# A three-layer network of attention, gated recurrent, stick-breaking and pooling mixers

A Trainium2 kernel in Tile, and a series of changes to it. Each change is traced through the code, then its result is given.

The layers first build a program of groups, generators and small jobs, and `run` then walks it in order. From the third on, weight chunks are loaded by GPSIMD DMAs into "wh" tiles. ScalarE and an accumulating DMA leave the low part in "wl", so a weight product is a sum of fp32r matmuls, in most cases into the four "mm" PSUM banks. VectorE and ScalarE evacuate the banks into rotating SBUF tags "e", "s" and "r", while generators such as `attention` and `mlstm` are stepped between groups on the "q" banks. Semaphores and slots come from the framework: a tile takes its slot at its first write and gives it up after its last accessor.

## The inputs

The reference program's inputs, by name, type and shape:

~~~text
x: float32 [1, 512, 1024]
p: float32 [1, 1, 512, 256]
ln1: float32 [1, 1024]
w_in: float32 [1, 1024, 9744]
w_a2: float32 [1, 16, 512]
b_a: float32 [1, 512]
gla_gn: float32 [1, 1024]
w_o_gla: float32 [1, 1024, 1024]
w_o_attn: float32 [1, 512, 1024]
w_out: float32 [1, 1024, 1024]
ln2: float32 [1, 1024]
w_mlp1: float32 [1, 1024, 4096]
w_mlp2: float32 [1, 4096, 1024]
ln3: float32 [1, 1024]
w_pp: float32 [1, 256, 1024]
w_pg: float32 [1, 1024, 1024]
rel_bias: float32 [32, 12]
ln_f: float32 [1024]
pre_norm_g_2: float32 [2, 1024]
post_norm_g_2: float32 [2, 1024]
w_in_ab_2: float32 [1, 1024, 9224]
conv_qk_2: float32 [1, 4, 2048]
bias_i_2: float32 [1, 4]
bias_f_2: float32 [1, 4]
head_norm_g_2: float32 [1, 1024]
w_out_ab_2: float32 [1, 2048, 1024]
w_in_c_2: float32 [1, 1024, 4096]
pool_w_2: float32 [1, 4, 512, 512]
pool_scale_2: float32 [1, 2048]
w_out_c_2: float32 [1, 2048, 1024]
~~~

## The kernel

This version passes the check below. Parts that the changes do not touch are left out, as marked.

~~~python
import math
from collections import deque
from contextlib import ExitStack
import numpy as np
import concourse.bass as bass
import concourse.tile as tile
from concourse import mybir
from concourse._compat import with_exitstack
F32 = mybir.dt.float32
F32R = mybir.dt.float32r
I32 = mybir.dt.int32
AF = mybir.ActivationFunctionType
ALU = mybir.AluOpType
P = 128
T = 512
D = 1024
KT = D // P
EPS = 1e-6
NEG = -1e30
EXPLN = "natural_log_exp_and_others"
A_Q, A_K, A_V, A_R, A_HA, A_ATT, A_GATE = 0, 512, 1024, 2048, 3072, 3088, 7696
B_QA, B_KA, B_VA, B_OA, B_ZA, B_IA, B_FA, B_QB, B_KB, B_VB, B_ZB = (
    0, 1024, 2048, 3072, 4096, 5120, 5124, 5128, 6152, 7176, 8200)
D_FF = 4096
C_W = 2048
POOL_WINDOWS = (2, 4, 8, 16)
VEC_SPEC = [("ln1", 8), ("ln2", 8), ("ln3", 8), ("ln_f", 8), ("pre_norm_g_2", 16),
            ("post_norm_g_2", 16), ("gla_gn", 8), ("b_a", 4), ("head_norm_g_2", 8),
            ("pool_scale_2", 16), ("conv_qk_2", 64)]
VOFF = {}
_o = 0
for _n, _w in VEC_SPEC:
    VOFF[_n] = _o
    _o += _w
NVEC = _o
WIDE = ((512, 0), (384, 128), (256, 256), (256, 256))
PLACE = ((0, 0), (1, 0), (2, 0), (2, 256))
BANKN = (512, 384, 512)
ALL = slice(0, T)
HALVES = (slice(0, T // 2), slice(T // 2, T))
SLOTS = {'e': 44, 's': 16, 'r': 16}
KIND = {"attention": "s", "gla": "r", "stick": "s", "mlstm": "r", "ml_out": "r", "ml_gates": "r"}
TAIL = 2
ROUNDS = "a0 z0 a1 a2 z1 a3 z2 z3"
BANKS = 2
NCONST = P + 64 + P
PAD = 88
POOLSQ = 1
PIECES = slice(0, 256), slice(256, 512), slice(512, 1024)
HEAD = [("x", 0), ("w", 0), ("x", 1), ("w", 1), ("w", 2)] + [("x", k) for k in range(2, KT)]
LAG = {'attention': (2, 5, 2), 'gla': (2, 3, 1, 2, 4), 'ml_gates': (5,), 'mlstm': (4, 0, 2), 'ml_out': (1, 0), 'stick': (0, 3, 3)}
QBANKS, PER_SLOT = 4, 2
HL_BUFS, LEAD = 5, 1
BIASW = (383, 255, 255)
N_ONEHOT = sum(BIASW)
def zs(t):
    return t.rearrange("p (i z) -> p z i", z=4)
class Net:
    def __init__(self, ctx, tc, io):
        self.tc, self.nc, self.io = tc, tc.nc, io
        self.sb = ctx.enter_context(tc.tile_pool(name="sb", bufs=1))
        self.ps = ctx.enter_context(tc.tile_pool(name="ps", bufs=1, space=bass.MemoryType.PSUM))
        self.dr = ctx.enter_context(tc.tile_pool(name="dr", bufs=1, space=bass.MemoryType.DRAM))
        self.n = 0
        self.blocks = []
        self.prog = []
        self.side = deque()
        self.jobs = deque()
        self.raw, self.hl = {}, {}
        self.nd = self.ns = 0
        self.taps = {}
        self.kind = "e"
    def _nm(self):
        self.n += 1
        return f"t{self.n}"
    def S(self, n=T, dt=F32, p=P, kind=None):
        k = kind or self.kind
        return self.sb.tile([p, n], dt, name=self._nm(), tag=k, bufs=SLOTS[k])
    def M(self, n=16, p=P):
        return self.sb.tile([p, n], F32, name=self._nm(), tag="m", bufs=24)
    def C(self, shape, dt=F32):
        nm = "c" + self._nm()
        return self.sb.tile(shape, dt, name=nm, tag=nm, bufs=1)
    def MM(self):
        return self.ps.tile([P, T], F32, name=self._nm(), tag="mm", bufs=4)
    def Q(self):
        return self.ps.tile([P, T], F32, name=self._nm(), tag="q", bufs=4)
    def tap(self, name, ap):
        if name in self.io:
            self.nc.sync.dma_start(self.io[name], ap)
    pin = False
    def pinned(self, ins):
        return self.tc.keep_in_program_order(ins) if self.pin else ins
    def act(self, out, in_, func, **kw):
        self.pinned(self.nc.scalar.activation(out, in_, func, **kw))
    def log1pexp(self, outs, ins, bias=0.0):
        last = None
        for o, x in zip(outs, ins):
            last = self.nc.scalar.activation(o, x, AF.Abs, bias=bias)
        with self.tc.issue_after(last.ins):
            last = self.nc.scalar.preload_act_table_set(EXPLN)
        with self.tc.issue_after(last.ins):
            for o in outs:
                last = self.nc.scalar.activation(o, o, AF.Exp, scale=-1.0)
        with self.tc.issue_after(last.ins):
            for o in outs:
                self.act(o, o, AF.Ln, bias=1.0)
    def tt(self, out, a, b, op):
        self.pinned(self.nc.vector.tensor_tensor(out, a, b, op=op))
    def mul(self, out, a, b):
        self.tt(out, a, b, ALU.mult)
    def add(self, out, a, b):
        self.tt(out, a, b, ALU.add)
    def sub(self, out, a, b):
        self.tt(out, a, b, ALU.subtract)
    def stt(self, out, a, s, b, op0=ALU.mult, op1=ALU.mult):
        self.pinned(self.nc.vector.scalar_tensor_tensor(out, a, s, b, op0=op0, op1=op1))
    def ts(self, out, a, s1, op0, s2=None, op1=None):
        if op1 is None:
            self.nc.vector.tensor_scalar(out, a, s1, None, op0=op0)
        else:
            self.nc.vector.tensor_scalar(out, a, s1, s2, op0=op0, op1=op1)
    def mm(self, out, lhsT, rhs, start, stop):
        self.nc.tensor.matmul(out, lhsT, rhs, start=start, stop=stop, skip_group_check=True)
    def vec(self, name, j):
        o = VOFF[name] + j
        return self.vecs[:, o:o + 1]
    def split(self, x, kind=None):
        h, l = (self.S(dt=F32R, p=x.shape[0], kind=kind) for _ in range(2))
        self.act(h, x, AF.Copy)
        self.sub(l, x, h.bitcast(F32))
        return h, l
    def split_n(self, x, n):
        h = self.S(dt=F32R)
        l = self.S(dt=F32R) if 2 * n > T else h[:, n:]
        self.act(h[:, 0:n], x[:, 0:n], AF.Copy)
        self.sub(l[:, 0:n], x[:, 0:n], h[:, 0:n].bitcast(F32))
        return h[:, 0:n], l[:, 0:n]
    def cols(self, pair, lo, n):
        return pair[0][:, lo:lo + n], pair[1][:, lo:lo + n]
    def at(self, tiles, j):
        b, lo = PLACE[j]
        return tiles[b][:, lo:lo + WIDE[j][0]]
    def at2(self, pairs, j):
        b, lo = PLACE[j]
        return self.cols(pairs[b], lo, WIDE[j][0])
    def causal(self, t, j, op):
        base = WIDE[j][1] - j * P
        n = P - base
        self.nc.gpsimd.affine_select(t[:, 0:n], t[:, 0:n], pattern=[[1, n]], compare_op=op, fill=0.0,
                                     base=base, channel_multiplier=-1)
    def split_scaled(self, x, g, pair=None, sl=ALL):
        h, l = pair or (self.S(dt=F32R), self.S(dt=F32R))
        self.act(h[:, sl], x[:, sl], AF.Copy, scale=g)
        self.stt(l[:, sl], x[:, sl], g, h[:, sl].bitcast(F32), ALU.mult, ALU.subtract)
        return h, l
    def load_chunk(self, j):
        while self.nd <= min(j, len(self.units) - 1):
            h, l = (self.sb.tile([P, 1024], F32R, name=self._nm(), tag=t, bufs=HL_BUFS) for t in ("wh", "wl"))
            self.nc.gpsimd.dma_start(h, self.io["wstream"][self.nd])
            self.hl[self.nd] = h, l
            self.nd += 1
    def split_chunk(self, j):
        while self.ns <= min(j, len(self.units) - 1):
            self.load_chunk(self.ns)
            h, l = self.hl[self.ns]
            self.act(l, h.bitcast(F32), AF.Copy, scale=-1.0)
            self.nc.gpsimd.dma_start(l, self.io["wstream"][self.ns], accum_op=ALU.add)
            self.ns += 1
            self.load_chunk(self.ns - 1 + LEAD)
    def load(self, dst, src):
        self.tc.keep_in_program_order(self.nc.sync.dma_start(dst, src))
    def unit(self, blocks, emit, evac=None, pre=None, byhalf=False):
        return {"blocks": blocks, "emit": emit, "evac": evac, "pre": pre, "byhalf": byhalf}
    def group(self, *units, joint=8, halves=False):
        self.prog.append(("units", units, (joint, halves)))
    def go(self, gen):
        self.prog.append(("go", gen, None))
    def wait(self):
        self.prog.append(("wait", None, None))
    def do(self, fn):
        self.prog.append(("do", fn, None))
    def use(self, n, slots):
        self.held.append([self.slot + slots, n])
    def take(self, n):
        e = [1 << 30, n]
        self.held.append(e)
        return e
    def give(self, e, slots):
        e[0] = self.slot + slots
    def step(self, e):
        self.kind = KIND[e["gen"].__name__]
        try:
            y = next(e["gen"])
        except StopIteration:
            self.side.remove(e)
            return
        finally:
            self.kind = "e"
        e["at"], e["need"] = self.slot + y[0], y[1]
        e["if"] = y[2] if len(y) > 2 else None
    def pump(self):
        self.slot += 1
        done = 0
        for e in list(self.side):
            busy = sum(n for t, n in self.held if t > self.slot)
            if e["at"] <= self.slot and busy + e["need"] <= QBANKS and (e["if"] is None or e["if"]()):
                self.step(e)
                done += 1
                if done == PER_SLOT:
                    break
        self.held = [h for h in self.held if h[0] > self.slot]
    def run(self):
        self.units = [u for kind, us, _ in self.prog if kind == "units" for u in us]
        self.slot, self.held, self.side = 0, [], []
        i = 0
        for kind, x, how in self.prog:
            if kind == "go":
                e = {"gen": x}
                self.side.append(e)
                self.step(e)
            elif kind == "wait":
                while self.side:
                    self.pump()
            elif kind == "do":
                x()
            else:
                m = len(x)
                self.split_chunk(i + HL_BUFS - 2)
                self.load_chunk(i + HL_BUFS - 1)
                for _ in range(m):
                    self.pump()
                    if self.jobs:
                        self.jobs.popleft()()
                joint, halves = how
                hl = [self.hl.pop(i + q) for q in range(m)]
                for sl in HALVES if halves else (ALL,):
                    lists = [u["emit"](*hl[q], *((sl,) if halves else ())) for q, u in enumerate(x)]
                    for k in range(max(len(l) for l in lists)):
                        for l in lists[:joint]:
                            if k < len(l):
                                for f in l[k]:
                                    f()
                    for l in lists[joint:]:
                        for fs in l:
                            for f in fs:
                                f()
                    for u in x:
                        if u["byhalf"] and u["evac"]:
                            u["evac"](sl)
                for u in x:
                    if u["pre"]:
                        u["pre"]()
                for u in x:
                    if not u["byhalf"] and u["evac"]:
                        u["evac"]()
                i += m
    def fm(self, wname, lead, col, xs, evac, k0=0, hold=None, first=True, last=True, pre=None, byhalf=False):
        st = hold if hold is not None else {}
        def emit(h, l, sl=ALL):
            fresh = first and (sl.start == 0 or byhalf > 1)
            if fresh:
                st["ps"] = self.MM()
            ps = st["ps"][:, sl]
            out = []
            for k in range(8):
                xh, xl = (t[:, sl] for t in xs[k0 + k])
                wh, wl = h[:, k * P:(k + 1) * P], l[:, k * P:(k + 1) * P]
                s, e = fresh and k == 0, last and k == 7
                out.append([
                    lambda ps=ps, a=wh, b=xh, s=s: self.mm(ps, a, b, s, False),
                    lambda ps=ps, a=wh, b=xl: self.mm(ps, a, b, False, False),
                    lambda ps=ps, a=wl, b=xh, e=e: self.mm(ps, a, b, False, e)])
            return out
        ev = (lambda *sl: evac(st["ps"], *sl)) if last else None
        blocks = [(wname, lead, (k0 + k) * P, col, P) for k in range(8)]
        return self.unit(blocks, emit, ev, pre, byhalf)
    def narrow(self, name, xs, evac, pre=None, bank=None):
        st = {}
        def emit(h, l, sl=ALL):
            if sl.start == 0:
                st["ps"] = (bank or self.MM)()
                hv, lv = (t.rearrange("p (k c) -> p k c", c=P)[:, :, 64:] for t in (h, l))
                self.nc.gpsimd.tensor_copy(hv, lv)
            ps = st["ps"][:, sl]
            out = []
            for k in range(8):
                xh, xl = (t[:, sl] for t in xs[k])
                w, s = h[:, k * P:(k + 1) * P], k == 0 and sl.start == 0
                out.append([
                    lambda a=w, b=xh, s=s: self.mm(ps, a, b, s, False),
                    lambda a=w, b=xl, e=k == 7: self.mm(ps, a, b, False, e)])
            return out
        def both(out, r):
            n = out.shape[0]
            t = self.S(p=n)
            self.mul(out, st["ps"][0:n, :], r[0:n, :])
            self.mul(t, st["ps"][64:64 + n, :], r[64:64 + n, :])
            self.add(out, out, t)
        return self.unit([(name, 0, k * P, 0, P) for k in range(8)], emit, lambda: evac(both), pre)
    def fm_multi(self, wname, lead, col, nt, nk, xs, evac, k0=0, bank=None):
        st = {}
        def emit(h, l):
            st["ps"] = [(bank or self.MM)() for _ in range(nt)]
            out = []
            for n in range(nt):
                ps = st["ps"][n]
                for k in range(nk):
                    o = (n * nk + k) * P
                    xh, xl = xs[k0 + k]
                    wh, wl = h[:, o:o + P], l[:, o:o + P]
                    s, e = k == 0, k == nk - 1
                    out.append([
                        lambda ps=ps, a=wh, b=xh, s=s: self.mm(ps, a, b, s, False),
                        lambda ps=ps, a=wh, b=xl: self.mm(ps, a, b, False, False),
                        lambda ps=ps, a=wl, b=xh, e=e: self.mm(ps, a, b, False, e)])
            return out
        def ev():
            for n in range(nt):
                evac(n, st["ps"][n])
        blocks = [(wname, lead, (k0 + k) * P, col + n * P, P) for n in range(nt) for k in range(nk)]
        return self.unit(blocks, emit, ev)
    def tok(self, pieces, xs, z, evac, nk=8):
        st, fs = {}, {}
        parts = nk // 2
        def sel(x, j):
            if z:
                return x.rearrange("p (i z) -> p z i", z=4)[:, j]
            return x[:, j * P:(j + 1) * P]
        def mk(part):
            def emit(h, l):
                if part == 0:
                    st["ps"] = [self.MM() for _ in range(4)]
                for k in range(2):
                    xh, xl = xs[part * 2 + k]
                    w = slice(k * T, (k + 1) * T)
                    for j in range(4):
                        s = part == 0 and k == 0
                        e = part == parts - 1 and k == 1
                        fs[part, k, j] = lambda o=st["ps"][j], a=(sel(xh, j), sel(xl, j)), b=(h[:, w], l[:, w]), s=s, e=e: (
                            self.mm3(o, a, b, s, e))
                if part < parts - TAIL:
                    return [[fs[part, k, j] for j in range(4)] for k in range(2)]
                if part < parts - 1:
                    return [[]]
                return [[fs[p, k, j] for p in range(parts - TAIL, parts) for k in range(2)]
                        + [lambda j=j: evac(j, st["ps"][j])] for j in range(4)]
            return emit
        us = []
        for part in range(parts):
            b = [(name, lead, (part * 2 + k) * P, col, n) for k in range(2) for name, lead, col, n in pieces]
            us.append(self.unit(b, mk(part)))
        for u in us[:parts - TAIL]:
            self.group(u)
        self.group(*us[parts - TAIL:])
    def mm3(self, out, a, b, start, stop):
        (ah, al), (bh, bl) = a, b
        self.mm(out, ah, bh, start, False)
        self.mm(out, ah, bl, False, stop and al is None)
        if al is not None:
            self.mm(out, al, bh, False, stop)
    def rnorm(self, pair, n):
        ps = self.Q()
        self.mm3(ps, (self.onesr, None), pair, True, True)
        r = self.S()
        self.rsq(r, ps, n)
        return r
    def sums(self, ps, col, accs, js=range(4), first=True):
        for j in js:
            for i, a in enumerate(accs):
                self.mm(ps[:, col + j:col + j + 1], a[:, j * P:(j + 1) * P], self.ones[:, 0:1],
                        first and j == js[0] and i == 0, i == len(accs) - 1)
    def rsq(self, out, in_, n):
        self.act(out, in_, AF.Sqrt, scale=1.0 / n, bias=self.eps)
        self.nc.vector.reciprocal(out, out)
    def rtoken(self, accs, n, out, js=range(4)):
        ps = self.Q()
        self.sums(ps, 0, accs, js)
        c = slice(js[0], js[-1] + 1)
        self.rsq(out[:, c], ps[:, c], n)
    def rspread(self, r, js=range(4)):
        ps = self.Q()
        for j in js:
            self.mm(ps[:, j * P:(j + 1) * P], r[:, j:j + 1].broadcast_to((P, P)), self.ident, j == js[0], True)
        return ps
    def spread(self, r):
        t = self.S()
        self.act(t, self.rspread(r), AF.Copy)
        return t
    def accum(self, st, key, sq, last):
        if key not in st:
            st[key] = sq
        elif last:
            self.add(st[key], st[key], sq)
        else:
            self.nc.gpsimd.tensor_tensor(st[key], st[key], sq, op=ALU.add)
    def silu_psum(self, ps, r):
        z = self.S()
        self.mul(z, ps, r)
        self.act(z, z, AF.Silu)
        return z
    def piece(self, j, k):
        s = PIECES[k]
        return self.raw[j][s.start // T][:, s.start % T:s.start % T + s.stop - s.start]
    def setup(self):
        nc, io = self.nc, self.io
        self.eps = self.C([P, 1])
        nc.vector.memset(self.eps, EPS)
        self.M(1)
        self.C([P, PAD])
        for k in "esr":
            self.S(kind=k)
        for t in ("wh", "wl"):
            self.sb.tile([P, 1024], F32R, name=self._nm(), tag=t, bufs=HL_BUFS)
        self.act(self.M(1), self.eps, AF.Square)
        self.vecs = self.C([P, NVEC])
        nc.sync.dma_start(self.vecs, io["vecs"])
        self.xt = [self.S() for _ in range(KT)]
        for j in range(2):
            self.raw[j] = self.S(kind="s"), self.S(kind="s")
            self.hl[j] = tuple(self.sb.tile([P, 1024], F32R, name=self._nm(), tag=t, bufs=HL_BUFS)
                               for t in ("wh", "wl"))
        self.nd = self.ns = 2
        for what, k in HEAD:
            if what == "x":
                nc.sync.dma_start(self.xt[k], io["xT"][k * P:(k + 1) * P, :])
            else:
                for j in range(2):
                    nc.sync.dma_start(self.piece(j, k), io["wstream"][j][:, PIECES[k]])
        consts = self.C([P, NCONST])
        nc.sync.dma_start(consts, io["consts"])
        self.ident = consts[:, 0:P]
        self.icnt = consts[:, P:P + 64]
        self.cmask = consts[:, P + 64:].bitcast(I32)
        self.ones = self.C([P, P])
        self.onesr = self.C([P, P], F32R)
        self.smask = self.C([P, T])
        nc.vector.memset(self.ones, 1.0)
        nc.vector.tensor_copy(self.onesr, self.ones)
        nc.vector.memset(self.smask, 1.0)
        nc.vector.memset(self.smask.rearrange("p (c k) -> p c k", k=P)[:, :, 0:1], 0.0)
    def layer_a(self):
        nc = self.nc
        self.xs = [None] * KT
        st = {}
        def prologue():
            self.setup()
            self.pin = True
            for what, k in HEAD:
                if what == "x":
                    self.xs[k] = self.split_scaled(self.xt[k], self.vec("ln1", k))
                else:
                    for j in range(2):
                        h, l = (t[:, PIECES[k]] for t in self.hl[j])
                        r = self.piece(j, k)
                        self.act(h, r, AF.Copy)
                        self.sub(l, r, h.bitcast(F32))
            self.split_chunk(2)
            self.pin = False
            for k in range(KT):
                sq = self.S()
                if k < POOLSQ:
                    nc.gpsimd.tensor_tensor(sq, self.xt[k], self.xt[k], op=ALU.mult)
                else:
                    self.act(sq, self.xt[k], AF.Square)
                self.accum(st, "acc", sq, k >= POOLSQ)
            self.xt = None
        self.do(prologue)
        def norm1():
            acc = st["acc"]
            ps = self.Q()
            self.sums(ps, 0, (acc,))
            av = acc.rearrange("p (i z) -> p z i", z=4)
            for j in range(4):
                self.mm(ps[:, 4 + j:5 + j], av[:, j], self.ones[:, 0:1], False, True)
            self.rtok = self.M(8)
            self.rsq(self.rtok, ps[:, 0:8], D)
            self.r1 = self.spread(self.rtok)
        xs = self.xs
        AT = [{"q": [None] * 3, "k": [None] * 3} for _ in range(4)]
        VT = [None] * 3
        def qk_unit(h, g, which, pre=None):
            col = A_ATT + g * 1536 + (0 if which == "q" else 512) + h * P
            def evac(ps):
                t = self.S()
                o, ps, r = (t, ps, self.r1) if g == 0 else (
                    t.rearrange("p (z i) -> p z i", z=4), zs(ps), zs(self.r1))
                if which == "q":
                    self.stt(o, ps, P ** -0.5, r)
                else:
                    self.mul(o, ps, r)
                AT[h][which][g] = t
            return self.fm("w_in", 0, col, xs, evac, pre=pre)
        def v_units(g):
            VT[g] = [None] * 4
            def evac(j, ps):
                VT[g][j] = self.S()
                o = 4 if g else 0
                self.act(VT[g][j], ps, AF.Copy, scale=self.rtok[:, o + j:o + j + 1])
            self.tok([("w_in", 0, A_ATT + g * 1536 + 1024, T)], xs, g > 0, evac)
        def qk_head(h, pre=None):
            self.group(qk_unit(h, 0, "q", pre), qk_unit(h, 0, "k"), qk_unit(h, 1, "q"), joint=2)
            self.group(qk_unit(h, 1, "k"))
            for w in "qk":
                self.group(qk_unit(h, 2, w))
        def qk_head1(h):
            for g in range(3):
                for w in "qk":
                    self.group(qk_unit(h, g, w))
        self.oatt = [None] * 4
        qk_head(0, norm1)
        self.do(self.bias_tables)
        for g in range(3):
            v_units(g)
        self.go(self.attention(0, AT, VT))
        qk_head1(1)
        self.go(self.attention(1, AT, VT))
        qk_head1(2)
        self.go(self.attention(2, AT, VT))
        qk_head1(3)
        self.go(self.attention(3, AT, VT))
        G = {"v": [[None, None] for _ in range(4)], "q": [None] * 4, "k": [None] * 4,
             "sr": [None] * 8}
        def ha_evac(both):
            t = self.S(p=16)
            both(t, self.r1)
            G["ha"], G["wa2"] = self.split(t), self.split(self.wa2)
        self.group(self.narrow("ha", xs, ha_evac))
        for c in range(2):
            def evac(j, ps, c=c):
                G["v"][j][c] = self.S()
                self.act(G["v"][j][c], ps, AF.Copy, scale=self.rtok[:, j:j + 1])
# ... lines 533 to 536 left out
                def evac(ps, nm=nm, h=h):
                    t = self.S()
                    self.mul(t, ps, self.r1)
                    G[nm][h] = t
                self.group(self.fm("w_in", 0, base + h * P, xs, evac))
            for d in range(2):
                def evac(ps, n=2 * h + d):
                    G["sr"][n] = self.silu_psum(ps, self.r1)
# ... lines 545 to 547 left out
        def gate(which, n):
            def evac(ps):
                t = self.S()
                self.mul(t, ps, self.r1)
                self.act(t, t, AF.Sigmoid)
                sg[which, n] = t
            self.group(self.fm("w_in", 0, A_GATE + which * D + n * P, xs, evac))
        mix = [None] * 8
        part = {}
        def yg(n):
            def evac(ps):
                t = sg[0, n]
                self.mul(t, ps, t)
                part[n] = t
            self.group(self.fm("w_o_gla", 0, n * P, self.og, evac))
        def ya(n0):
            def evac(i, ps):
                t = sg[1, n0 + i]
                self.mul(t, ps, t)
                self.add(t, t, part[n0 + i])
                mix[n0 + i] = self.split(t)
            self.group(self.fm_multi("w_o_attn", 0, n0 * P, 2, 4, self.oatt, evac))
# ... lines 570 to 581 left out
        X = [None] * 8
        def reload():
            for k in range(KT):
                X[k] = self.S()
                self.load(X[k], self.io["xT"][k * P:(k + 1) * P, :])
        self.do(reload)
        st2 = {}
        xs2 = [None] * 8
        for n in range(8):
            def evac(ps, n=n):
                self.add(X[n], ps, X[n])
                sq = self.S()
                self.act(sq, X[n], AF.Square)
                xs2[n] = self.split_scaled(X[n], self.vec("ln2", n))
                self.accum(st2, "acc", sq, n == 7)
            self.group(self.fm("w_out", 0, n * P, mix, evac))
        def norm2():
            ps = self.Q()
            self.mm3(ps, (self.onesr, None), self.split(st2["acc"]), True, True)
            self.rr2 = self.S()
            self.ts(self.rr2, ps, 1.0 / D, ALU.mult, EPS, ALU.add)
            nc.vector.reciprocal(self.rr2, self.rr2)
        st3 = {}
        xs3 = [None] * 8
        PX = []
        def load_p():
            for k in range(2):
                t = self.S()
                self.load(t, self.io["pT"][k * P:(k + 1) * P, :])
                PX.append(self.split(t))
            tri = self.S(2 * P)
            self.load(tri, self.io["tri"])
            self.trir = self.C([P, 2 * P], F32R)
            nc.gpsimd.tensor_copy(self.trir, tri)
        for half in range(2):
# ... lines 617 to 620 left out
            for n in range(16):
                def evac(ps, n=n, h1=h1):
                    t = self.S()
                    self.act(t, ps, AF.Relu)
                    sq = self.S()
                    self.stt(sq, ps, 0.0, t, ALU.max, ALU.mult)
                    h, l = (self.S(dt=F32R, kind="rs"[n % 2]) for _ in range(2))
                    self.act(h, t, AF.Square)
                    self.sub(l, sq, h.bitcast(F32))
                    h1[n] = (h, l)
# ... lines 631 to 654 left out
        def embed(c):
            def evac(i, ps):
                t = self.S()
                self.act(t, ps, AF.Copy)
                pp[c * 4 + i] = t
            self.group(self.fm_multi("w_pp", 0, c * T, 4, 2, PX, evac, bank=self.Q))
        def norm3():
            r = self.M(4)
            self.rtoken((st3["acc"],), D, r)
            self.r3 = self.spread(r)
            self.gb = self.M(8)
            self.mul(self.gb, self.vecs[:, VOFF["ln_f"]:VOFF["ln_f"] + 8],
                     self.vecs[:, VOFF["pre_norm_g_2"]:VOFF["pre_norm_g_2"] + 8])
# ... lines 668 to 671 left out
        for n in range(8):
            def evac(ps, sl=ALL, n=n):
                if sl.start == 0:
                    tmp[n] = self.S(kind="s"), self.S(kind="r"), self.S(kind="r")
                t, s1, s2 = (x[:, sl] for x in tmp[n])
                self.mul(t, ps[:, sl], self.r3[:, sl])
# ... lines 678 to 698 left out
    def bias_tables(self):
# ... lines 700 to 704 left out
        nc.gpsimd.memset(self.rb, NEG)
        io = self.io
        for dst, src in ((self.oh[1], io["onehot"][:, 0:T]), (self.oh[0], io["onehot"][:, T:N_ONEHOT]),
                         (self.rb[0:32, :], io["rel_bias"]), (self.wa2, io["w_a2"]), (self.bif[0:4, :], io["b_i"]),
                         (self.bif[32:36, :], io["b_f"])):
            self.load(dst, src)
        self.bdram = self.dr.tile([12, 1024], F32, name="bdram", tag="bdram")
        oh = [(0, self.oh[1], T), (T, self.oh[0], N_ONEHOT - T)]
        for o, t, n in oh:
            ps = self.Q()
            self.mm(ps[0:12, 0:n], self.rb, t, True, True)
            sb = self.S(p=12)
            nc.vector.tensor_copy(sb[:, 0:n], ps[0:12, 0:n])
            nc.sync.dma_start(self.bdram[:, o:o + n], sb[:, 0:n])
        self.skew, o = [], 0
        for g, w in enumerate(BIASW):
            t = self.dr.tile([4, P * w], F32, name=f"skew{g}", tag=f"skew{g}")
            nc.sync.dma_start(t.rearrange("h (p w) -> h p w", w=w),
                                self.bdram[4 * g:4 * g + 4, None, o:o + w].broadcast_to((4, P, w)))
            self.skew.append(t)
            o += w
    def toeplitz(self, dst, g, h, n):
        w = BIASW[g]
        base = self.skew[g][h:h + 1, 127:128]
        src = bass.AP(tensor=base.tensor, offset=base.offset, ap=[[w - 1, P], [1, n]])
        self.nc.sync.dma_start(dst, src)
    def attention(self, h, AT, VT):
        nc = self.nc
# ... lines 733 to 740 left out
        L = []
        def reduce(ps, lo, n, bias, col, dst):
            nc.vector.tensor_tensor_reduce(dst[:, lo:lo + n], ps[:, lo:lo + n], bias, scale=1.0, scalar=-3e38,
                                           op0=ALU.add, op1=ALU.max, accum_out=mx[:, col:col + 1])
# ... lines 745 to 788 left out
        dn = self.dr.tile([2, T], F32, name=self._nm(), tag="dn", bufs=2)
        dc = self.dr.tile([2, T], F32, name=self._nm(), tag="dc", bufs=2)
        oth = self.M(16)
        tv = oth.rearrange("p (c j) -> p c j", c=2)
        for c in range(2):
            nc.sync.dma_start(dn[c].rearrange("(n p) -> p n", p=P), ov[:, c, 0:4])
            nc.sync.dma_start(dc[c].rearrange("(p z) -> p z", z=4), ov[:, c, 4:8])
        for c in range(2):
            nc.sync.dma_start(tv[:, c, 0:4], dc[c].rearrange("(n p) -> p n", p=P))
            nc.sync.dma_start(tv[:, c, 4:8], dn[c].rearrange("(p z) -> p z", z=4))
        m8, ab, w = self.M(8), self.M(16), self.M(8)
        self.tt(m8, own[:, 0:8], oth[:, 0:8], ALU.max)
# ... lines 801 to 816 left out
        PT = []
# ... lines 818 to 827 left out
        def vt(g, j):
            return VT[g][j][:, h * P:(h + 1) * P]
# ... lines 830 to 847 left out
    def gla(self, h, G):
# ... lines 849 to 894 left out
        ST = [None]
# ... lines 896 to 934 left out
    def layer_b(self):
        nc = self.nc
        X, xs, stf = self.X, self.xsB, self.stf
        def normb():
# ... lines 939 to 950 left out
            self.xdram = self.dr.tile([D, T], F32, name="xdram", tag="xdram")
            for n in range(8):
                nc.sync.dma_start(self.xdram[n * P:(n + 1) * P, :], X[n])
                X[n] = None
        W = "w_in_ab_2"
        GT = {}
        def gates_evac(both):
            t, zf = self.S(p=36), self.S(p=4)
            both(t, self.rb_)
            self.ts(zf, t[32:36, :], self.bif[32:36, :], ALU.add)
            self.ts(t[0:4, :], t[0:4, :], self.bif[0:4, :], ALU.add)
            GT["i"], GT["f"] = t[0:4, :], zf
        gu = self.narrow("gates", xs, gates_evac, pre=normb, bank=self.Q)
        VA = [[None] * 4 for _ in range(4)]
        VB = [[None] * 4 for _ in range(4)]
        def v_units(c):
            def evac(j, ps):
                r = self.rtok[:, j:j + 1]
                h, l = self.S(dt=F32R), self.S(dt=F32R)
                self.act(h, ps, AF.Copy, scale=r)
                self.stt(l, ps, r, h.bitcast(F32), ALU.mult, ALU.subtract)
                VA[j][c], VB[j][c] = self.cols((h, l), 0, 256), self.cols((h, l), 256, 256)
            self.tok([(W, 0, B_VA + c * 256, 256), (W, 0, B_VB + c * 256, 256)], xs, False, evac)
        ML = [{"q": [None] * 2, "k": [None] * 2, "so": [None] * 2, "sz": [None] * 2} for _ in range(4)]
        SB = [{} for _ in range(8)]
# ... lines 976 to 989 left out
        def qk_ml(h):
            us = [conv_unit(h, d, w) for d in range(2) for w in "qk"]
            if h == 0:
                self.group(us[0], gu, halves=True)
                self.acol = None
                self.go(self.ml_gates(GT))
                us = us[1:]
            for u in us:
                self.group(u)
# ... lines 999 to 1001 left out
                def ev_o(ps, d=d):
                    t = self.S()
                    self.mul(t, ps, self.rb_)
                    self.act(t, t, AF.Sigmoid)
                    ML[h]["so"][d] = t
                def ev_z(ps, d=d):
                    ML[h]["sz"][d] = self.silu_psum(ps, self.rb_)
# ... lines 1009 to 1014 left out
            def ev_q(ps):
                t = self.S()
                self.stt(t, ps, P ** -0.5, self.rb_)
                SB[h]["q"] = t
            def ev_k(ps):
                t = self.S()
                self.mul(t, ps, self.rb_)
                SB[h]["k"] = t
            self.group(self.fm(W, 0, B_QB + h * P, xs, ev_q))
            self.group(self.fm(W, 0, B_KB + h * P, xs, ev_k))
        def z_sb(h):
            def ev(ps):
                SB[h]["sz"] = self.silu_psum(ps, self.rb_)
                self.sb_out(h, SB)
            self.group(self.fm(W, 0, B_ZB + h * P, xs, ev))
        def rnd_a(i):
            qk_ml(i)
            v_units(i)
            self.go(self.mlstm(i, ML, VA))
            qk_sb(2 * i)
            self.go(self.stick(2 * i, SB, VB))
            qk_sb(2 * i + 1)
            self.go(self.stick(2 * i + 1, SB, VB))
        def rnd_z(i):
            oz_ml(i)
            self.go(self.ml_out(i, ML))
            for h in (2 * i, 2 * i + 1):
                z_sb(h)
# ... lines 1043 to 1045 left out
        def unspill():
            for n in range(8):
                X[n] = self.S(kind="r")
                self.load(X[n], self.xdram[n * P:(n + 1) * P, :])
                self.stt(X[n], X[n], self.vec("ln_f", n), self.r3f)
# ... lines 1051 to 1053 left out
        for n in range(8):
            hold = {}
            def evac(ps, sl=ALL, n=n):
                if sl.start == 0:
                    self.Y[n], self.stp[n] = self.S(kind="s"), self.S()
                self.act(self.stp[n][:, sl], ps[:, sl], AF.Square)
                self.act(self.Y[n][:, sl], ps[:, sl], AF.Copy, scale=self.vec("post_norm_g_2", n))
                if n < 7:
                    self.accum(self.stp, "p", self.stp[n], n == 6)
                else:
                    self.start_c(sl)
# ... lines 1065 to 1071 left out
    def ml_gates(self, GT):
# ... lines 1073 to 1085 left out
        self.udram = self.dr.tile([8, T], F32, name="udram", tag="udram")
        nc.sync.dma_start(self.udram[0:4, :], u)
        nc.sync.dma_start(self.udram[4:8, :], b)
        yield LAG["ml_gates"][0], 1
        self.use(1, 1)
# ... lines 1091 to 1095 left out
    def mlstm(self, h, ML, VA):
# ... lines 1097 to 1100 left out
        for t, r in ((ub, h), (em, 4 + h)):
            nc.sync.dma_start(t, self.udram[r:r + 1, :].broadcast_to((P, T)))
        W = [self.S() for _ in BANKN]
        for b, n in enumerate(BANKN):
# ... lines 1105 to 1167 left out
    def stick(self, h, SB, VB):
# ... lines 1169 to 1197 left out
        A = [self.split_n(a[b], n) for b, n in enumerate(BANKN)]
# ... lines 1199 to 1204 left out
        self.act(o, ps, AF.Copy)
        self.tap(f"sb{h}", o)
        SB[h]["o"] = o
        self.sb_out(h, SB)
    def sb_out(self, h, SB):
        if "o" in SB[h] and "sz" in SB[h]:
            o = SB[h]["o"]
            self.mul(o, o, SB[h]["sz"])
            self.ya[8 + h] = self.split(o, "e")
    def layer_c(self):
        nc = self.nc
        X, Y = self.X, self.Y
# ... lines 1217 to 1236 left out
        def normc():
            r4 = self.M(4)
            self.rtoken((st["c"],), D, r4)
            self.rc = self.spread(r4)
            self.transpose_x()
        W = "w_in_c_2"
# ... lines 1243 to 1264 left out
        def z_unit(n):
            def evac(ps):
                sz[n] = self.silu_psum(ps, self.rc)
            return self.fm(W, 0, C_W + n * P, xs, evac)
        def lazy(g):
            class L:
                def __getitem__(s, k):
                    return pooled[g * 4 + k]
            return L()
        def pw(g):
            for c in range(2):
                def evac(i, ps, c=c):
                    n = g * 4 + c * 2 + i
                    t = sz[n]
                    self.stt(t, ps, self.vec("pool_scale_2", n), t)
                    mixed[n] = self.split(t, "rs"[n % 2])
                self.group(self.fm_multi("pool_w_2", g, c * 256, 2, 4, lazy(g), evac))
# ... lines 1282 to 1292 left out
        def load_g():
            self.pgb = [self.S(), self.S()]
            for i in range(2):
                self.load(self.pgb[i], self.io["pg1"][0:1, i * T:(i + 1) * T].broadcast_to((P, T)))
            for j in range(4):
                ss[j] = self.M(2)
        self.do(load_g)
        def out_rows(j):
            r = self.M(1)
            self.act(r, ss[j][:, 1:2], AF.Sqrt, scale=1.0 / D, bias=ss[j][:, 0:1])
            nc.vector.reciprocal(r, r)
            for i in range(2):
                y = Yt[j][i]
                self.stt(y, y, r, self.xt5[j][i], ALU.mult, ALU.add)
                (nc.sync if i else nc.scalar).dma_start(
                    self.io["out"][j * P:(j + 1) * P, i * T:(i + 1) * T], y)
        for c in range(2):
            def evac(j, ps, c=c):
# ... lines 1311 to 1322 left out
    def transpose_x(self):
        X = self.X
# ... lines 1325 to 1327 left out
                def job(j=j, i=i):
                    ps = self.Q()
                    for n in range(4):
                        self.nc.tensor.transpose(ps[:, n * P:(n + 1) * P],
                                                 X[4 * i + n][:, j * P:(j + 1) * P], self.ident)
                    t = self.S()
                    self.act(t, ps, AF.Copy)
                    self.xt5[j][i] = t
                self.jobs.append(job)
@with_exitstack
def build(ctx: ExitStack, tc: tile.TileContext, io):
    net = Net(ctx, tc, io)
    net.layer_a()
    net.layer_b()
    net.layer_c()
    net.run()
def plan():
    net = Net.__new__(Net)
    net.prog, net.nc, net.n = [], None, 0
    net.layer_a()
    net.layer_b()
    net.layer_c()
    return [u["blocks"] for kind, us, _ in net.prog if kind == "units" for u in us]
def _bucket(n):
    nf = np.maximum(n, 1).astype(np.float32)
    large = 16 + (np.log(nf / 16) / np.log(2048 / 16) * 16).astype(np.int32)
    return np.where(n < 16, n, np.minimum(large, 31)).astype(np.int32)
def constants():
# ... lines 1356 to 1368 left out
    icnt = np.tile((1.0 / np.arange(1, 65)).astype(f), (P, 1))
    return {"consts": np.concatenate([np.eye(P, dtype=f), icnt, cm], axis=1), "onehot": oh, "tri": tri}
def layout(inputs):
# ... lines 1372 to 1388 left out
    for name, n in VEC_SPEC:
        if name == "conv_qk_2":
            vs.append(a[name].reshape(4, 16, P).transpose(2, 1, 0).reshape(P, 64))
        else:
            vs.append(a[name].reshape(n, P).T)
    m = {"wstream": ws, "vecs": np.concatenate(vs, axis=1), "xT": a["x"][0].T, "pT": a["p"][0, 0].T,
         "rel_bias": a["rel_bias"], "w_a2": a["w_a2"][0],
         "pg1": a["post_norm_g_2"][1:2],
# ... lines 1397 to 1399 left out
def kernel(**inputs):
# ... lines 1401 to 1404 left out
    io = {k: nc.dram_tensor(k, v.shape, mybir.dt.from_np(v.dtype), kind="ExternalInput").ap()
          for k, v in arrays.items()}
    io["out"] = nc.dram_tensor("out", (T, D), F32, kind="ExternalOutput").ap()
    with tile.TileContext(nc) as tc:
        build(tc, io)
    r = run_bass_kernel_spmd(nc, [arrays], core_ids=[0])
    return r.results[0]["out"][None]
~~~

## The check

Each version is built for the chip and then run in the instruction-level simulator with its race detector on. The run must end, and the outputs must be finite and agree with the reference within bounds. A version can fail by a data race (a PSUM bank conflict among them), a semaphore race, a deadlock, NaN or inf, wrong values, a read of memory that it has not written, or a refusal by the build. The simulator fills memory that was never written with NaN and refuses most reads of bytes that still belong to an earlier tile. Tile gives a tile its slot at its first write; tiles of one tag take their slots in the order in which the code first writes them, while other ready work may be reordered; a deadlock over slots is found when the kernel is built.

## Change 1, to the kernel above

~~~diff
--- before.py
+++ after.py
@@ -38,19 +38,20 @@
 BANKN = (512, 384, 512)
 ALL = slice(0, T)
 HALVES = (slice(0, T // 2), slice(T // 2, T))
-SLOTS = {'e': 44, 's': 16, 'r': 16}
+SLOTS = {'e': 30, 's': 16, 'r': 16}
 KIND = {"attention": "s", "gla": "r", "stick": "s", "mlstm": "r", "ml_out": "r", "ml_gates": "r"}
 TAIL = 2
 ROUNDS = "a0 z0 a1 a2 z1 a3 z2 z3"
 BANKS = 2
 NCONST = P + 64 + P
 PAD = 88
+AHEAD = 4
 POOLSQ = 1
-PIECES = slice(0, 256), slice(256, 512), slice(512, 1024)
-HEAD = [("x", 0), ("w", 0), ("x", 1), ("w", 1), ("w", 2)] + [("x", k) for k in range(2, KT)]
+PIECES = slice(0, 256), slice(256, 1024)
+HEAD = [("x", 0), ("w", 0), ("x", 1), ("w", 1)] + [("x", k) for k in range(2, KT)]
 LAG = {'attention': (2, 5, 2), 'gla': (2, 3, 1, 2, 4), 'ml_gates': (5,), 'mlstm': (4, 0, 2), 'ml_out': (1, 0), 'stick': (0, 3, 3)}
 QBANKS, PER_SLOT = 4, 2
-HL_BUFS, LEAD = 5, 1
+RAW_BUFS, HL_BUFS, LEAD = 2, 4, 1
 BIASW = (383, 255, 255)
 N_ONEHOT = sum(BIASW)
 def zs(t):
@@ -399,9 +400,6 @@
         self.mul(z, ps, r)
         self.act(z, z, AF.Silu)
         return z
-    def piece(self, j, k):
-        s = PIECES[k]
-        return self.raw[j][s.start // T][:, s.start % T:s.start % T + s.stop - s.start]
     def setup(self):
         nc, io = self.nc, self.io
         self.eps = self.C([P, 1])
@@ -410,14 +408,14 @@
         self.C([P, PAD])
         for k in "esr":
             self.S(kind=k)
-        for t in ("wh", "wl"):
-            self.sb.tile([P, 1024], F32R, name=self._nm(), tag=t, bufs=HL_BUFS)
+        for t, n in (("raw", RAW_BUFS), ("wh", HL_BUFS), ("wl", HL_BUFS)):
+            self.sb.tile([P, 1024], F32 if t == "raw" else F32R, name=self._nm(), tag=t, bufs=n)
         self.act(self.M(1), self.eps, AF.Square)
         self.vecs = self.C([P, NVEC])
         nc.sync.dma_start(self.vecs, io["vecs"])
         self.xt = [self.S() for _ in range(KT)]
         for j in range(2):
-            self.raw[j] = self.S(kind="s"), self.S(kind="s")
+            self.raw[j] = self.sb.tile([P, 1024], F32, name=self._nm(), tag="raw", bufs=RAW_BUFS)
             self.hl[j] = tuple(self.sb.tile([P, 1024], F32R, name=self._nm(), tag=t, bufs=HL_BUFS)
                                for t in ("wh", "wl"))
         self.nd = self.ns = 2
@@ -426,7 +424,7 @@
                 nc.sync.dma_start(self.xt[k], io["xT"][k * P:(k + 1) * P, :])
             else:
                 for j in range(2):
-                    nc.sync.dma_start(self.piece(j, k), io["wstream"][j][:, PIECES[k]])
+                    nc.sync.dma_start(self.raw[j][:, PIECES[k]], io["wstream"][j][:, PIECES[k]])
         consts = self.C([P, NCONST])
         nc.sync.dma_start(consts, io["consts"])
         self.ident = consts[:, 0:P]
@@ -452,7 +450,7 @@
                 else:
                     for j in range(2):
                         h, l = (t[:, PIECES[k]] for t in self.hl[j])
-                        r = self.piece(j, k)
+                        r = self.raw[j][:, PIECES[k]]
                         self.act(h, r, AF.Copy)
                         self.sub(l, r, h.bitcast(F32))
             self.split_chunk(2)
~~~

The change gives the first two weight chunks a "raw" tag of their own, merges three PIECES into two, lowers HL_BUFS to 4 and cuts the "e" slots to 30. Two things are to be checked: whether the "e" tiles live at once in layer_a and later never need more than 30 slots, and whether split_chunk and load_chunk prepare every chunk of a group within four "wh"/"wl" slots.

`split_scaled` makes two "e" tiles for each of the eight `xs` pairs, 16 in all, and `spread` makes one for `self.r1`. `v_units` makes four for each of three groups, so `VT` holds 12, which every head reads through `vt(g, j)`. Even with all of `AT[0]` released, 29 stay. `qk_head1(1)` writes six more before `self.go(self.attention(1, AT, VT))`: 35 against 30.

For the weights, `self.split_chunk(i + HL_BUFS - 2)` splits through i + 2 and the load reaches i + 3, so a three-unit group and one chunk ahead fill exactly four slots.

The "e" circle closes in head 1. `AT[1]["q"][0]` takes slot 30 and `AT[1]["k"][0]` waits. Slots go in code order, so the results of k0, q1, k1 and q2 fill all four "mm" banks. The k2 matmuls get no bank and keep all 16 `xs` tiles and their chunk. The waiting `self.mul(o, ps, r)` keeps `self.r1`. `VT` and the q tile wait for `attention(1, AT, VT)`, which needs that k. No slot can come free.

Verdict: it deadlocks.

Result: the version deadlocked.

~~~text
DeadlockException: Deadlock detected!
Tile t170_966 (needed by I-967, InstTensorTensor from kernel.py::110) is waiting for a slot of tag 'e' of pool 'sb' (bufs=30); all of that tag's slots are held by t103_497, t104_511, t105_525, t106_539, t119_625, t120_639, t121_653, t122_667, t135_753, t136_767, t137_781, t138_795, t145_836, t30_112, t31_113, t32_120, t33_121, t34_128, t35_129, t36_132, t37_133, t38_136, t39_137, t40_140, t41_141, t42_144, t43_145, t44_148, t45_149, t63_270.
Tile t185_1069 (needed by I-1070, InstMatmult from kernel.py::125) is waiting for a slot of tag 'mm' of pool 'ps' (bufs=4); all of that tag's slots are held by t169_941, t173_973, t177_1005, t181_1037.
[cut]
~~~

## Change 2, to the kernel above

~~~diff
--- before.py
+++ after.py
@@ -226,8 +226,7 @@
                 x()
             else:
                 m = len(x)
-                self.split_chunk(i + HL_BUFS - 2)
-                self.load_chunk(i + HL_BUFS - 1)
+                self.split_chunk(i + HL_BUFS - 1)
                 for _ in range(m):
                     self.pump()
                     if self.jobs:
~~~

The change replaces the pair of calls in run by split_chunk(i + HL_BUFS - 1), so splitting and, through LEAD, loading each reach one chunk further. Two things are to be checked: whether the "wh" load of chunk i + HL_BUFS can wait for chunk i's slot without blocking that chunk's matmuls, and whether narrow's gpsimd.tensor_copy into its "wh" tile can run while that load waits.

With `HL_BUFS` at 5 the call splits through chunk i + 4, and its line `self.load_chunk(self.ns - 1 + LEAD)` asks for chunk i + 5. Chunks i to i + 4 fill the five "wh" slots, so that DMA needs chunk i's slot; at i = 0, chunk 5 waits for chunk 0. Chunk i's matmuls need their own two tiles, the `xs` pairs and a bank, never chunk i + 5. Splitting i + 4 reuses slots that only earlier groups read, and "wl" of i + 5 is first written by the next group's split. The wait therefore runs one way, from load to matmuls.

In `narrow`, `self.nc.gpsimd.tensor_copy(hv, lv)` comes after that load in the code, on the same engine. Its "wh" tile had its first write from its own load, so the order of first writes does not hold the copy back. The load's `dma_start` is not wrapped in `keep_in_program_order`. The copy is ready work and is issued before the load that lacks a slot; the matmuls follow, chunk i is released, and the load proceeds. The split arithmetic is unchanged.

Verdict: it passes the check.

Result: the version passed the check.

## Change 3, to the kernel above

This one passes the check and is taken as given; later changes start from it.

~~~diff
--- before.py
+++ after.py
@@ -38,19 +38,20 @@
 BANKN = (512, 384, 512)
 ALL = slice(0, T)
 HALVES = (slice(0, T // 2), slice(T // 2, T))
-SLOTS = {'e': 44, 's': 16, 'r': 16}
+SLOTS = {'e': 46, 's': 16, 'r': 16}
 KIND = {"attention": "s", "gla": "r", "stick": "s", "mlstm": "r", "ml_out": "r", "ml_gates": "r"}
 TAIL = 2
 ROUNDS = "a0 z0 a1 a2 z1 a3 z2 z3"
 BANKS = 2
 NCONST = P + 64 + P
 PAD = 88
+AHEAD = 4
 POOLSQ = 1
-PIECES = slice(0, 256), slice(256, 512), slice(512, 1024)
-HEAD = [("x", 0), ("w", 0), ("x", 1), ("w", 1), ("w", 2)] + [("x", k) for k in range(2, KT)]
+PIECES = slice(0, 256), slice(256, 1024)
+HEAD = [("x", 0), ("w", 0), ("x", 1), ("w", 1)] + [("x", k) for k in range(2, KT)]
 LAG = {'attention': (2, 5, 2), 'gla': (2, 3, 1, 2, 4), 'ml_gates': (5,), 'mlstm': (4, 0, 2), 'ml_out': (1, 0), 'stick': (0, 3, 3)}
 QBANKS, PER_SLOT = 4, 2
-HL_BUFS, LEAD = 5, 1
+RAW_BUFS, HL_BUFS, LEAD = 2, 4, 1
 BIASW = (383, 255, 255)
 N_ONEHOT = sum(BIASW)
 def zs(t):
@@ -399,9 +400,6 @@
         self.mul(z, ps, r)
         self.act(z, z, AF.Silu)
         return z
-    def piece(self, j, k):
-        s = PIECES[k]
-        return self.raw[j][s.start // T][:, s.start % T:s.start % T + s.stop - s.start]
     def setup(self):
         nc, io = self.nc, self.io
         self.eps = self.C([P, 1])
@@ -410,14 +408,14 @@
         self.C([P, PAD])
         for k in "esr":
             self.S(kind=k)
-        for t in ("wh", "wl"):
-            self.sb.tile([P, 1024], F32R, name=self._nm(), tag=t, bufs=HL_BUFS)
+        for t, n in (("raw", RAW_BUFS), ("wh", HL_BUFS), ("wl", HL_BUFS)):
+            self.sb.tile([P, 1024], F32 if t == "raw" else F32R, name=self._nm(), tag=t, bufs=n)
         self.act(self.M(1), self.eps, AF.Square)
         self.vecs = self.C([P, NVEC])
         nc.sync.dma_start(self.vecs, io["vecs"])
         self.xt = [self.S() for _ in range(KT)]
         for j in range(2):
-            self.raw[j] = self.S(kind="s"), self.S(kind="s")
+            self.raw[j] = self.sb.tile([P, 1024], F32, name=self._nm(), tag="raw", bufs=RAW_BUFS)
             self.hl[j] = tuple(self.sb.tile([P, 1024], F32R, name=self._nm(), tag=t, bufs=HL_BUFS)
                                for t in ("wh", "wl"))
         self.nd = self.ns = 2
@@ -426,7 +424,7 @@
                 nc.sync.dma_start(self.xt[k], io["xT"][k * P:(k + 1) * P, :])
             else:
                 for j in range(2):
-                    nc.sync.dma_start(self.piece(j, k), io["wstream"][j][:, PIECES[k]])
+                    nc.sync.dma_start(self.raw[j][:, PIECES[k]], io["wstream"][j][:, PIECES[k]])
         consts = self.C([P, NCONST])
         nc.sync.dma_start(consts, io["consts"])
         self.ident = consts[:, 0:P]
@@ -452,7 +450,7 @@
                 else:
                     for j in range(2):
                         h, l = (t[:, PIECES[k]] for t in self.hl[j])
-                        r = self.piece(j, k)
+                        r = self.raw[j][:, PIECES[k]]
                         self.act(h, r, AF.Copy)
                         self.sub(l, r, h.bitcast(F32))
             self.split_chunk(2)
~~~

## Change 4, on top of change 3

~~~diff
--- before.py
+++ after.py
@@ -38,7 +38,7 @@
 BANKN = (512, 384, 512)
 ALL = slice(0, T)
 HALVES = (slice(0, T // 2), slice(T // 2, T))
-SLOTS = {'e': 46, 's': 16, 'r': 16}
+SLOTS = {'e': 30, 's': 16, 'r': 16}
 KIND = {"attention": "s", "gla": "r", "stick": "s", "mlstm": "r", "ml_out": "r", "ml_gates": "r"}
 TAIL = 2
 ROUNDS = "a0 z0 a1 a2 z1 a3 z2 z3"
@@ -51,7 +51,7 @@
 HEAD = [("x", 0), ("w", 0), ("x", 1), ("w", 1)] + [("x", k) for k in range(2, KT)]
 LAG = {'attention': (2, 5, 2), 'gla': (2, 3, 1, 2, 4), 'ml_gates': (5,), 'mlstm': (4, 0, 2), 'ml_out': (1, 0), 'stick': (0, 3, 3)}
 QBANKS, PER_SLOT = 4, 2
-RAW_BUFS, HL_BUFS, LEAD = 2, 4, 1
+RAW_BUFS, HL_BUFS, LEAD = 2, 8, 1
 BIASW = (383, 255, 255)
 N_ONEHOT = sum(BIASW)
 def zs(t):
~~~

The change raises HL_BUFS from 4 to 8, which deepens the weight lookahead in run, and lowers the "e" slots from 46 to 30. Two things are to be checked: whether split_chunk and load_chunk never need more than eight "wh"/"wl" slots before the oldest chunk is released, and whether 30 slots hold all "e" tiles, such as xs, AT and VT, that are live together.

With `HL_BUFS` at 8, `self.split_chunk(i + HL_BUFS - 2)` splits through chunk i + 6 and the load reaches i + 7. Chunks i to i + 7 fill eight slots of "wh", and i + 7 reuses the slot of i - 1, which the preceding group reads. Eight slots cover the lookahead.

The "e" tiles that outlast head 0 are 16 for the eight `xs` pairs, one for `self.r1`, and 12 for `VT`, four in each of three groups. `qk_head1(1)` adds six for `AT[1]` before `self.go(self.attention(1, AT, VT))` reads any: 35 against 30.

`AT[1]["q"][0]` takes the thirtieth slot, and `AT[1]["k"][0]` waits for one. Later "e" tiles queue behind it, so k0, q1, k1 and q2 sit unevacuated in the four "mm" banks. The k2 matmuls wait for a bank and keep every `xs` tile; their chunk and the seven after it hold all eight "wh" slots. `self.r1` is an operand of the waiting `self.mul(o, ps, r)`. `VT` and the q tile need `attention(1, AT, VT)`, which needs the missing k. The circle is closed.

Verdict: it deadlocks.

Result: the version deadlocked.

~~~text
DeadlockException: Deadlock detected!
Tile t178_986 (needed by I-987, InstTensorTensor from kernel.py::110) is waiting for a slot of tag 'e' of pool 'sb' (bufs=30); all of that tag's slots are held by t111_517, t112_531, t113_545, t114_559, t127_645, t128_659, t129_673, t130_687, t143_773, t144_787, t145_801, t146_815, t153_856, t30_112, t31_113, t32_120, t33_121, t34_128, t35_129, t36_132, t37_133, t38_136, t39_137, t40_140, t41_141, t42_144, t43_145, t44_148, t45_149, t71_290.
Tile t193_1089 (needed by I-1090, InstMatmult from kernel.py::125) is waiting for a slot of tag 'mm' of pool 'ps' (bufs=4); all of that tag's slots are held by t177_961, t181_993, t185_1025, t189_1057.
[cut]
~~~
